# A change to a kernel

A Trainium2 kernel in Tile for eight cores. Each change is traced through the code before it is run; then its result is given, and at the end why.

## The inputs

From the reference program:

~~~python
D_MODEL = 1024
BATCH = 1
SEQ = 1024
DEPTH = 1
CHUNK = 64
D_MIX = D_MODEL
SB_HEADS = 8
SB_HEAD_DIM = 64
D_SB = SB_HEADS * SB_HEAD_DIM
CONV_GROUPS = 8
D_CONV = D_MIX - D_SB
CONV_WIDTH = 3
Q_BLOCK = 128
D_IN_PROJ = 3 * D_SB + 3 * D_CONV
PEER_HEADS = 8
N_KEYS = 128
N_EXPERTS = N_KEYS * N_KEYS
D_KEY = 256
D_HALF = D_KEY // 2
TOPK_HALF = 16
TOPK = 16
TOKEN_BLOCK = 128
EPS = 1e-6
kernel_name = "hymba_stickbreak_shortconv_peer_block"
_drawn_inputs = setup_float32
def setup_float32(seed: int = 0) -> dict:
    key = jax.random.key(0)
    ks = jax.random.split(key, 16)
    f32 = jnp.float32
    def gain(k, n):
        return (1.0 + 0.02 * jax.random.normal(k, (DEPTH, n))).astype(f32)
    return {
        "x": jax.random.normal(ks[0], (BATCH, SEQ, D_MODEL), f32),
        "norm1_g": gain(ks[1], D_MODEL),
        "w_in": jax.random.normal(ks[2], (DEPTH, D_MODEL, D_IN_PROJ), f32) * D_MODEL ** -0.5,
        "q_norm_g": gain(ks[3], SB_HEAD_DIM),
        "k_norm_g": gain(ks[4], SB_HEAD_DIM),
        "conv_w": jax.random.normal(ks[5], (DEPTH, CONV_WIDTH, D_CONV), f32) * CONV_WIDTH ** -0.5,
        "sb_out_g": gain(ks[6], D_SB),
        "conv_out_g": gain(ks[7], D_CONV),
        "w_out": jax.random.normal(ks[8], (DEPTH, D_MIX, D_MODEL), f32) * D_MIX ** -0.5,
        "norm2_g": gain(ks[9], D_MODEL),
        "peer_w_q": jax.random.normal(ks[10], (DEPTH, D_MODEL, PEER_HEADS * D_KEY), f32) * D_MODEL ** -0.5,
        "peer_sub_keys": jax.random.normal(ks[11], (DEPTH, 2, N_KEYS, D_HALF), f32) * D_HALF ** -0.5,
        "peer_u": jax.random.normal(ks[12], (DEPTH, N_EXPERTS, D_MODEL), f32) * D_MODEL ** -0.5,
        "peer_v": jax.random.normal(ks[13], (DEPTH, N_EXPERTS, D_MODEL), f32) * 0.5,
    }
def setup_float32(seed=0):
    import zlib
    import numpy as np
    out = dict(_drawn_inputs(seed))
    spreads = {}
    factors = {'q_norm_g': 11.161,
     'k_norm_g': 15.521,
     'conv_out_g': 2.81,
     'sb_out_g': 5.178,
     'norm2_g': 3.55}
    for name, (base, spread) in spreads.items():
        noise = np.random.default_rng([zlib.crc32(name.encode()), seed]).standard_normal(out[name].shape)
        drawn = base * np.exp(spread * noise) if base else spread * noise
        out[name] = __import__('jax').numpy.asarray(drawn.astype(out[name].dtype))
    for name, factor in factors.items():
        out[name] = (out[name] * factor).astype(out[name].dtype)
    return out
def setup_inputs():
    return {k: jnp.asarray(v).astype(jnp.bfloat16) for k, v in setup_float32(0).items()}
~~~

## The kernel

This version passes the check below.

~~~python
from concourse import mybir, bass
AF = mybir.ActivationFunctionType
OP = mybir.AluOpType
AX = mybir.AxisListType
BF = mybir.dt.bfloat16
F16 = mybir.dt.float16
F32 = mybir.dt.float32
I32 = mybir.dt.int32
GROUPS = [list(range(8))]
EPS = 1e-6
KB = 1024
NH = 2
TH = 512
TO = 64
BIG = 1.0e30
def input_shard_spec():
    cores = ("core_a", "core_b", "hbm")
    return {"peer_u": (None, cores, None), "peer_v": (None, cores, None)}
def kernel(tc, ins, outs):
    nc = tc.nc
    pid = nc.sync.partition_id()
    pida = nc.scalar.partition_id()
    x = ins["x"][0]
    out = outs[0][0]
    E = mybir.EngineType
    big_cm = tc.sbuf_pool(name="big", bufs=1)
    nrm_cm = tc.sbuf_pool(name="nrm", bufs=1)
    ps_cm = tc.psum_pool(name="ps", bufs=8)
    with big_cm as big, nrm_cm as nrm, ps_cm as psp:
        def bt(shape, dt, off, name):
            return big.tile(shape, dt, name=name, offset=off)
        turn = {}
        def rt(shape, dt, offs, name):
            turn[name] = turn.get(name, -1) + 1
            return bt(shape, dt, offs[turn[name] % len(offs)], name)
        def ps(shape=(128, 512), dt=F32, name="b", tag="b"):
            return psp.tile(list(shape), dt, name=name, tag=tag, bufs=3 if tag == "u" else 5)
        def bcast(dst, src, **kw):
            with tc.collective(replica_groups=GROUPS, shared_outs=[dst], sems=1) as cc:
                (r,) = cc.sems
                inc = cc.remote_dma_broadcast_einops(dst, src, remote_sem=r, **kw)
                cc.wait_inc(r, inc, acquire=[dst])
        g1t = nrm.tile([8, 128], BF, name="g1t")
        nc.scalar.dma_start(out=g1t[:], in_=ins["norm1_g"][0].rearrange("(a p) -> a p", p=128))
        xT = bt([128, 8, 1024], BF, 112 * KB, "xT")
        wraw = bt([128, 6, 8, 64], BF, 144 * KB, "wraw")
        wi = ins["w_in"][0].rearrange("(a p) (g c) -> p a g c", p=128, g=6)
        def load_x(n, d):
            nc.sync.dma_start_transpose(out=xT[:, d:d + 2, n * 512:(n + 1) * 512], in_=x[n * 512:(n + 1) * 512, d * 128:(d + 2) * 128])
        for i in range(6):
            nc.scalar.dma_start(out=wraw[:, i], in_=wi[:, :, i, bass.ds(pida * 64, 64)])
            if i < 4:
                load_x(0, 2 * i)
        pidp = nc.gpsimd.partition_id()
        gt = nrm.tile([31, 128], BF, name="gt")
        nc.vector.memset(gt[:], 0.0)
        nc.gpsimd.dma_start(out=gt[16:17, 0:64], in_=ins["q_norm_g"][:, :])
        nc.gpsimd.dma_start(out=gt[17:18, 0:64], in_=ins["k_norm_g"][:, :])
        nc.gpsimd.dma_start(out=gt[28:31, 0:64], in_=ins["conv_w"][0][:, bass.ds(pidp * 64, 64)])
        nc.gpsimd.dma_start(out=gt[0:8, :], in_=ins["norm2_g"][0].rearrange("(a p) -> a p", p=128))
        nc.gpsimd.dma_start(out=gt[8:16, 0:64], in_=ins["sb_out_g"][0].rearrange("(a p) -> a p", p=64))
        nc.gpsimd.dma_start(out=gt[8:16, 64:128], in_=ins["conv_out_g"][0].rearrange("(a p) -> a p", p=64))
        for d in range(0, 8, 2):
            load_x(1, d)
        UT = [bt([128, 8, 1024], BF, 16 * KB * e, f"UT{e}") for e in range(2)]
        def load_u(e, d):
            nc.sync.dma_start_transpose(out=UT[e][:, d:d + 2, :],
                                        in_=ins["peer_u"][0][e * 1024:(e + 1) * 1024, d * 128:(d + 2) * 128])
        wout = bt([128, 8, 1024], BF, 32 * KB, "wout")
        for d in range(0, 8, 2):
            load_u(0, d)
        kT = nrm.tile([128, 2, 128], BF, name="keysT")
        for j in range(2):
            nc.sync.dma_start_transpose(out=kT[:, j, :], in_=ins["peer_sub_keys"][0, j])
        for r in range(0, 8, 4):
            for half in range(2):
                nc.sync.dma_start(out=wout[half * 64:half * 64 + 64, r:r + 4],
                                  in_=ins["w_out"][0][half * 512 + r * 64:half * 512 + (r + 4) * 64, :].rearrange("(r p) d -> p r d", p=64))
        xoT = []
        for h in range(NH):
            t = bt([128, 8, TO], BF, (144 + h) * KB, f"xoT{h}")
            nc.sync.dma_start(out=t[:], in_=xT[:, :, bass.ds(pid * TO + h * TH, TO)])
            xoT.append(t)
        wq = nrm.tile([128, 8, 256], BF, name="wq")
        ones = nrm.tile([128, 128], BF, name="ones")
        nc.vector.memset(ones[:], 1.0)
        blk = nrm.tile([128, 128], BF, name="blk")
        nc.vector.memset(blk[:], 0.0)
        nc.vector.memset(blk[0:64, 0:64], 1.0)
        nc.vector.memset(blk[64:128, 64:128], 1.0)
        idb = nrm.tile([128, 128], BF, name="idb")
        nc.gpsimd.affine_select(out=idb[:], in_=ones[:], pattern=[[1, 128]], base=0,
                                channel_multiplier=-1, compare_op=OP.is_equal, fill=0.0)
        tri = nrm.tile([128, 128], BF, name="tri")
        nc.gpsimd.affine_select(out=tri[:], in_=ones[:], pattern=[[-1, 128]], base=0,
                                channel_multiplier=1, compare_op=OP.is_gt, fill=0.0)
        hid = nrm.tile([128, 128], BF, name="hid")
        nc.gpsimd.tensor_tensor(hid[:], tri[:], idb[:], op=OP.add)
        nc.gpsimd.tensor_scalar(hid[:], hid[:], -BIG, None, op0=OP.mult)
        idf = nrm.tile([128, 128], F32, name="idf")
        nc.gpsimd.tensor_copy(idf[:], idb[:])
        iot = nrm.tile([128, 128], I32, name="iot")
        nc.gpsimd.iota(iot[:], pattern=[[1, 128]], base=0, channel_multiplier=0)
        iotc = nrm.tile([128, 50], I32, name="iotc")
        segs = []
        off = 0
        for a in range(8):
            nb = 16 // (a + 1)
            segs.append((a, off, nb))
            nc.gpsimd.iota(iotc[:, off:off + nb], pattern=[[1, nb]], base=a * 16, channel_multiplier=0)
            off += nb
        nc.gpsimd.iota(iotc[:, off:off + 8], pattern=[[16, 8]], base=8 * 16, channel_multiplier=0)
        tail_off = off
        iotm = nrm.tile([128, 128, 16], BF, name="iotm")
        nc.gpsimd.tensor_copy(iotm[:], iot[:].unsqueeze(2).to_broadcast([128, 128, 16]))
        sel = nrm.tile([128, 4, 128], BF, name="sel")
        nc.gpsimd.memset(sel[:], 0.0)
        def fill_sel():
            nc.vector.tensor_reduce(out=sel[:, 0, 0:16], in_=idb[:].rearrange("p (r i) -> p i r", i=16), axis=AX.X, op=OP.max)
            for m in range(1, 4):
                nc.vector.tensor_copy(sel[:, m, 32 * m:32 * m + 16], sel[:, 0, 0:16])
        epsc = nrm.tile([128, 1], F32, name="epsc")
        nc.vector.memset(epsc[:], EPS)
        pre = nrm.tile([128, 1], F32, name="pre")
        nc.scalar.activation(pre[:], epsc[:], AF.Sqrt)
        warm = ps(name="warm", tag="u")
        N2 = [slice(0, 512), slice(512, 1024)]
        pj = [[ps(name=f"pj{g}{n}", tag="b" if n == 0 else "u") for n in range(2)] for g in range(3)]
        pcs = ps([128, 2, 4, 4], F32, name="pc")
        pc = [pcs[:, 0], pcs[:, 1]]
        wg = [bt([128, 8, 128], F16, (64 + 2 * g) * KB, f"wg{g}") for g in range(3)]
        sq = [bt([128, 1024], BF, (80 + 2 * d) * KB, f"sq{d}") for d in range(8)]
        g1c = nrm.tile([128, 8], F32, name="g1c")
        gc = nrm.tile([128, 31], F32, name="gc")
        gqk = nrm.tile([128, 1], F32, name="gqk")
        def project_one(n, d, g):
            nc.tensor.matmul(pj[g][n][:], wg[g][:, d, :], xT[:, d, N2[n]], start=(d == 0), stop=(d == 7))
        def project(n, d):
            for g in range(3):
                project_one(n, d, g)
        def column_squares(n):
            ds = (1, 3, 5, 6, 7) if n == 0 else range(8)
            for j in range(4):
                for d in ds:
                    c = n * 512 + j * 128
                    nc.tensor.matmul(pc[n][:, j, 0:1], sq[d][:, c:c + 128], ones[:, 0:1], start=(d == ds[0]), stop=(d == 7))
        def square_x(n, d, eng=None):
            (eng or nc.vector).tensor_tensor(sq[d][:, N2[n]], xT[:, d, N2[n]], xT[:, d, N2[n]], op=OP.mult)
        def load_phase():
            for _ in range(6):
                nc.tensor.matmul(warm[:], ones[:], ones[:, 0:1].to_broadcast([128, 512]), start=True, stop=True)
            g1p = ps([128, 8], BF, "g1p", "b")
            nc.tensor.transpose(g1p[:], g1t[:], idb[0:8, 0:8])
            nc.vector.tensor_copy(g1c[:], g1p[:])
            for i in range(6):
                nc.vector.tensor_tensor(wg[i // 2][:, :, (i % 2) * 64:(i % 2) * 64 + 64], wraw[:, i],
                                        g1c[:].unsqueeze(2).to_broadcast([128, 8, 64]), op=OP.mult)
                if 1 <= i <= 3:
                    for d in (2 * i - 2, 2 * i - 1):
                        square_x(0, d)
                    nc.vector.tensor_tensor(sq[d][:, 0:512], sq[d][:, 0:512], sq[d - 1][:, 0:512], op=OP.add)
            for d in range(8):
                project_one(0, d, 0)
            for d in (6, 7):
                nc.scalar.activation(sq[d][:, N2[0]], xT[:, d, N2[0]], AF.Square)
        def gains():
            gp = ps([128, 31], BF, "gp")
            nc.tensor.transpose(gp[:], gt[:], idb[0:31, 0:31])
            nc.vector.tensor_copy(gc[:], gp[:])
            nc.vector.scalar_tensor_tensor(gqk[0:64], gc[0:64, 16:17], 8.0, gc[0:64, 17:18], op0=OP.mult, op1=OP.mult)
            nc.gpsimd.tensor_copy(gob[:], gc[:, 8:16].unsqueeze(2).to_broadcast([128, 8, TO]))
        def rsqrt(dst, xin, tmp):
            nc.vector.tensor_scalar(dst.bitcast(I32), xin.bitcast(I32), -0.5, float(0x5f3759df), op0=OP.mult, op1=OP.add)
            for _ in range(2):
                nc.vector.scalar_tensor_tensor(tmp, dst, -0.5, xin, op0=OP.mult, op1=OP.mult)
                nc.vector.tensor_tensor(tmp, tmp, dst, op=OP.mult)
                nc.vector.scalar_tensor_tensor(dst, tmp, 1.5, dst, op0=OP.add, op1=OP.mult)
        H = slice(64, 128)
        L = slice(0, 64)
        f = []
        for n in range(2):
            o4 = 48 * KB + 8 * KB * n
            f.append(dict(
                sqk=bt([128, 512], BF, (182 + n) * KB, f"sqk{n}"),
                rr=nrm.tile([128, 3, 4], F32, name=f"rr{n}"),
                rk=nrm.tile([128, 4], F32, name=f"rk{n}"),
                wide=bt([128, 4, 2, 64], F32, o4, f"wide{n}"),
                qf=bt([64, 512], F32, o4 + 2 * KB, f"qf{n}"),
                iv=bt([64, 512], F32, o4 + 4 * KB, f"iv{n}"),
                iv2=bt([64, 512], F32, o4 + 6 * KB, f"ivq{n}"),
                q=bt([64, 512], F16, (176 + n) * KB, f"qT{n}"),
                k=bt([64, 512], F16, (178 + n) * KB, f"kN{n}"),
                vx=bt([128, 512], BF, (180 + n) * KB, f"vx{n}"),
                bc=bt([128, 512], BF, (150 + n) * KB, f"bc{n}"),
                v=bt([128, 4, 64], BF, 72 * KB + 512 * n, f"vs{n}"),
                u0=bt([128, 512], F32, 160 * KB + 8 * KB * n, f"u0{n}"),
                u=bt([128, 514], F32, 162 * KB + 8 * KB * n, f"uu{n}"),
                y=bt([128, 512], F32, 164 * KB + 8 * KB * n + 512, f"y{n}"),
                mixed=bt([128, TH], BF, (73 + n) * KB, f"mixed{n}")))
        mixed = [f[n]["mixed"] for n in range(2)]
        def squares(n):
            t = f[n]
            nc.scalar.activation(t["sqk"][:], pj[0][n][:], AF.Square)
        def pc_squares(n):
            t = f[n]
            for j in range(4):
                nc.tensor.matmul(pc[n][:, j, 1:3], t["sqk"][:, j * 128:(j + 1) * 128], blk[:, 0:128:64], start=True, stop=True)
        def evac_k(n):
            if n == 0:
                nc.vector.tensor_copy(f[n]["k"][:], pj[0][n][H])
            else:
                nc.scalar.copy(f[n]["k"][:], pj[0][n][H])
        def evac_x(n):
            nc.scalar.copy(f[n]["vx"][:], pj[1][n][:])
        def evac_b(n):
            nc.scalar.copy(f[n]["bc"][:], pj[2][n][:])
            nc.scalar.activation(f[n]["iv2"][:], f[n]["iv"][:], AF.Square)
            nc.gpsimd.tensor_tensor(f[n]["u0"][L], f[n]["vx"][H], f[n]["bc"][H], op=OP.mult)
        def evac_q(n):
            nc.scalar.activation(f[n]["qf"][:], pj[0][n][L], AF.Identity, scale=gqk[L])
        def norms(n):
            t = f[n]
            rr = t["rr"]
            rx = rr if n == 0 else nrm.tile([128, 3, 4], F32, name="rx")
            nc.vector.tensor_scalar(rx[:, 0], pc[n][:, :, 0], 1.0 / 1024, EPS, op0=OP.mult, op1=OP.add)
            for i in (1, 2):
                nc.vector.scalar_tensor_tensor(rx[:, i], rx[:, 0], 64 * EPS, pc[n][:, :, i], op0=OP.mult, op1=OP.add)
            if n == 0:
                nc.scalar.activation(rr[:], rr[:], AF.Sqrt)
                nc.vector.reciprocal(rr[:], rr[:])
                nc.scalar.activation(pre[:], epsc[:], AF.Softplus)
            else:
                rs = nrm.tile([128, 3, 4], F32, name="rs")
                rsqrt(rr[:], rx[:], rs[:])
        def spread(n):
            t = f[n]
            rr = t["rr"]
            nc.vector.tensor_copy(t["wide"][:], rr[:, 0:2].rearrange("p i j -> p j i").unsqueeze(3).to_broadcast([128, 4, 2, 64]))
            nc.vector.tensor_scalar(t["rk"][:], rr[:, 2], -1.0, None, op0=OP.mult)
        def row_spread(n):
            t = f[n]
            wide = t["wide"]
            row = ps(name="row")
            for j in range(4):
                nc.tensor.matmul(row[:, j * 128:(j + 1) * 128], wide[:, j].rearrange("p i c -> p (i c)"), idf[:], start=True, stop=True)
            t["row"] = row
        def scaled_q(n):
            t = f[n]
            nc.vector.tensor_tensor(t["q"][:], t["qf"][:], t["row"][H], op=OP.mult)
        def scaled_iv(n):
            t = f[n]
            nc.scalar.copy(t["iv"][:], t["row"][L])
        def evac_v(n):
            t = f[n]
            vp = ps([128, 4, 64], BF, "vp")
            for j in range(4):
                nc.tensor.transpose(vp[:, j, :], t["vx"][L, j * 128:(j + 1) * 128], idb[0:64, 0:64])
            nc.vector.tensor_tensor(t["v"][:], vp[:], t["rr"][:, 0].unsqueeze(2).to_broadcast([128, 4, 64]), op=OP.mult)
        def conv_a(n):
            t = f[n]
            u = t["u"]
            nc.gpsimd.tensor_tensor(u[L, 2:514], t["u0"][L], t["iv2"][:], op=OP.mult)
            if n == 0:
                nc.gpsimd.memset(u[L, 0:2], 0.0)
            else:
                nc.gpsimd.tensor_copy(u[L, 0:2], f[0]["u"][L, 512:514])
            nc.gpsimd.tensor_scalar(t["y"][L], u[L, 2:514], gc[L, 30:31], None, op0=OP.mult)
            nc.gpsimd.tensor_tensor(t["u0"][L], t["bc"][L], t["iv"][:], op=OP.mult)
        def conv_tap(n, w):
            t = f[n]
            u, y = t["u"], t["y"]
            nc.vector.scalar_tensor_tensor(y[L], u[L, w:512 + w], gc[L, 28 + w:29 + w], y[L], op0=OP.mult, op1=OP.add)
        def conv_out(n):
            t = f[n]
            nc.vector.tensor_tensor(t["mixed"][H, :], t["y"][L], t["u0"][L], op=OP.mult)
        l2 = [bt([128, 512], F32, (96 + 2 * j) * KB, f"l2{j}") for j in range(8)]
        at = [dict(S=None, z={}, cols={}, a={}, o=None) for _ in range(2)]
        def att_z(q, j):
            A = at[q]
            c0 = max(0, 128 * j - 512 * q)
            N = 512 - c0
            A["cols"][j] = (c0, N)
            diag = j >= 4 * q
            z = ps(name="z")
            nc.tensor.matmul(z[:, :N], f[j // 4]["k"][:, (j % 4) * 128:(j % 4) * 128 + 128], f[q]["q"][:, c0:512],
                             start=True, stop=not diag)
            if diag:
                nc.tensor.matmul(z[:, 0:128], idb[:], hid[:], start=False, stop=True)
            A["z"][j] = z
        def att_step(q, j):
            A = at[q]
            c0, N = A["cols"][j]
            z, S = A["z"][j], A["S"]
            sp = rt([128, 512], F16, [128 * KB, 129 * KB, 75 * KB, 76 * KB], "sp")
            nc.scalar.activation(sp[:, c0:512], z[:, :N], AF.Softplus, scale=f[j // 4]["rr"][:, 2, j % 4:j % 4 + 1])
            nc.scalar.activation(l2[j][:, :N], z[:, :N], AF.Softplus, scale=f[j // 4]["rk"][:, j % 4:j % 4 + 1])
            C = ps(name="C")
            nc.tensor.matmul(C[:, :N], tri[:], sp[:, c0:512], start=True, stop=(S is None))
            if S is not None:
                c0p = A["c0p"]
                nc.tensor.matmul(C[:, c0p - c0:N], ones[:], S[:, c0p:512], start=False, stop=True)
            if j > 0:
                S2 = rt([128, 512], BF, [131 * KB, 132 * KB, 133 * KB], "S")
                if S is None:
                    nc.vector.tensor_copy(S2[:, c0:512], sp[:, c0:512])
                else:
                    if c0p > c0:
                        nc.vector.tensor_copy(S2[:, c0:c0p], sp[:, c0:c0p])
                    nc.vector.tensor_tensor(S2[:, c0p:512], sp[:, c0p:512], S[:, c0p:512], op=OP.add)
                A["S"] = S2
                A["c0p"] = c0
            nc.vector.tensor_tensor(l2[j][:, :N], l2[j][:, :N], C[:, :N], op=OP.add)
        def att_exp(q, j):
            A = at[q]
            c0, N = A["cols"][j]
            a = rt([128, 512], BF, [134 * KB, 135 * KB, 130 * KB, 77 * KB], "a")
            nc.scalar.activation(a[:, c0:512], l2[j][:, :N], AF.Exp, scale=-1.0)
            A["a"][j] = a
        def att_o(q, j):
            A = at[q]
            c0, N = A["cols"][j]
            if A["o"] is None:
                A["o"] = ps(name="o")
            nc.tensor.matmul(A["o"][0:64, c0:512], f[j // 4]["v"][:, j % 4, :], A["a"][j][:, c0:512], start=(j == 0), stop=(j == 4 * q + 3))
        def attend(q):
            nc.vector.tensor_copy(mixed[q][0:64, :], at[q]["o"][0:64, :])
        gob = nrm.tile([128, 8, TO], BF, name="gob")
        h2T = [bt([128, 8, 8, TO], BF, (64 + 8 * h) * KB, f"h2T{h}") for h in range(NH)]
        x1n = [bt([128, 1024], F32, (176 + 4 * h) * KB, f"x1n{h}") for h in range(NH)]
        x1q = bt([128, 8, 4, 32], F32, 184 * KB, "x1p")
        nc.gpsimd.memset(x1q[:], 0.0)
        x1p = [x1q, x1q]
        po = [{} for _ in range(NH)]
        def post_send(h):
            mr = bt([128, 8, TO], BF, 137 * KB, "mr")
            bcast(mr[:], mixed[h][:].rearrange("p (s t) -> p s t", s=8), rearrange="R p S t -> S p R t")
            po[h]["mr"] = mr
        def post_square(h):
            mr = po[h]["mr"]
            msq = bt([128, 8, TO], BF, 138 * KB, "msq")
            nc.vector.tensor_tensor(msq[:], mr[:], mr[:], op=OP.mult)
            mp = ps(name="mp", tag="u" if h == 0 else "b")
            for r in range(8):
                nc.tensor.matmul(mp[:, :TO], blk[:], msq[:, r, :], start=(r == 0), stop=(r == 7))
            mg = bt([128, 8, TO], F16, 139 * KB, "mg")
            nc.vector.tensor_tensor(mg[:], mr[:], gob[:], op=OP.mult)
            po[h].update(mp=mp, mg=mg)
        def post_norm(h, inside=lambda: None):
            mp, mg = po[h]["mp"], po[h]["mg"]
            mx = bt([128, TO], F32, 152 * KB, "mx")
            ms = bt([128, TO], F32, 152 * KB + 256, "ms")
            im = nrm.tile([128, TO], F32, name="im")
            nc.vector.tensor_scalar(mx[:], mp[:, :TO], 1.0 / 512, EPS, op0=OP.mult, op1=OP.add)
            inside()
            rsqrt(im[:], mx[:], ms[:])
            mn = bt([128, 8, TO], F16, 136 * KB, "mn")
            nc.vector.tensor_tensor(mn[:], mg[:], im[:].unsqueeze(1).to_broadcast([128, 8, TO]), op=OP.mult)
            po[h]["mn"] = mn
        def post_out(h, inside=lambda: None):
            mn = po[h]["mn"]
            xp = ps([128, 8, TO], F32, name="xp", tag="u" if h == 0 else "b")
            for d in range(8):
                if d == 4:
                    inside()
                for r in range(8):
                    nc.tensor.matmul(xp[:, d, :], wout[:, r, d * 128:(d + 1) * 128], mn[:, r, :], start=(r == 0), stop=(r == 7))
            po[h]["xp"] = xp
        def post_add(h):
            xp = po[h]["xp"]
            x1 = bt([128, 8, TO], F32, 140 * KB, "x1")
            xs = bt([128, 8, TO], BF, 142 * KB, "xs")
            for dd in (slice(0, 4), slice(4, 8)):
                nc.vector.tensor_tensor(x1[:, dd], xp[:, dd], xoT[h][:, dd], op=OP.add)
                nc.vector.tensor_tensor(xs[:, dd], x1[:, dd], x1[:, dd], op=OP.mult)
            np_ = ps(name="np", tag="u" if h == 0 else "b")
            for d in range(8):
                nc.tensor.matmul(np_[:, :TO], ones[:], xs[:, d, :], start=(d == 0), stop=(d == 7))
            xg = bt([128, 8, TO], F32, 112 * KB, "xg")
            nc.vector.tensor_tensor(xg[:], x1[:], gc[:, 0:8].unsqueeze(2).to_broadcast([128, 8, TO]), op=OP.mult)
            nx = bt([128, TO], F32, 152 * KB, "nx")
            ns = bt([128, TO], F32, 152 * KB + 256, "ns")
            iv2 = nrm.tile([128, TO], F32, name="iv2")
            nc.vector.tensor_scalar(nx[:], np_[:, :TO], 1.0 / 1024, EPS, op0=OP.mult, op1=OP.add)
            rsqrt(iv2[:], nx[:], ns[:])
            ho = bt([128, 8, TO], BF, 143 * KB, "ho")
            nc.vector.tensor_tensor(ho[:], xg[:], iv2[:].unsqueeze(1).to_broadcast([128, 8, TO]), op=OP.mult)
            nc.gpsimd.tensor_copy(x1p[h][:, :, :, 0:16], x1[:].rearrange("p d (m i) -> p d m i", m=4))
            bcast(h2T[h][:], ho[:], repeat="R p a t -> S p R a t")
        def x1_natural(h):
            for n in range(2):
                xt = ps([128, 4, 128], F32, name="xt")
                for d in range(4):
                    nc.tensor.transpose(xt[:, d, :], x1p[h][:, n * 4 + d].rearrange("p m i -> p (m i)"), idf[:])
                nc.scalar.copy(x1n[h][:, N2[n]], xt[:].rearrange("p a b -> p (a b)"))
        prs = [None] * NH
        def router(h):
            qT = bt([128, 2, 512], F16, 144 * KB, "qT")
            enc = bt([128, 4, 2, 128], I32, 146 * KB, "enc")
            cand = bt([128, 4, 50], F32, 150 * KB, "cand")
            ra = bt([128, 4, 16, 16], BF, 151 * KB, "ra")
            rb = bt([128, 4, 16, 16], F32, 153 * KB, "rb")
            tmp = bt([128, 2, 128], F32, 157 * KB, "tmp")
            for m in range(2):
                qp = ps(name="qp")
                for d in range(8):
                    nc.tensor.matmul(qp[:], wq[:, d, m * 128:(m + 1) * 128], h2T[h][:, :, d, :], start=(d == 0), stop=(d == 7))
                nc.scalar.copy(qT[:, m, :], qp[:])
            vv = nrm.tile([128, 4, 2, 16], F32, name="vv")
            for t in range(4):
                spx = ps([128, 2, 128], F32, "spx")
                for j in range(2):
                    nc.tensor.matmul(spx[:, j, :], qT[:, j, t * 128:(t + 1) * 128], kT[:, j, :], start=True, stop=True)
                nc.vector.scalar_tensor_tensor(enc[:, t], spx[:].bitcast(I32), -128,
                                               iot[:].unsqueeze(1).to_broadcast([128, 2, 128]),
                                               op0=OP.bitwise_and, op1=OP.bitwise_or)
                for j in range(2):
                    ev = enc[:, t, j, :].bitcast(F32)
                    nc.vector.max(vv[:, t, j, 0:8], ev)
                    nc.vector.match_replace(tmp[:, j, :], vv[:, t, j, 0:8], ev, -3.0e38)
                    nc.vector.max(vv[:, t, j, 8:16], tmp[:, j, :])
            ii = nrm.tile([128, 4, 2, 16], I32, name="ii")
            nc.vector.tensor_scalar(ii[:], vv[:].bitcast(I32), 127, None, op0=OP.bitwise_and)
            ib = nrm.tile([128, 4, 2, 16], BF, name="ib")
            nc.vector.tensor_copy(ib[:], ii[:])
            for a, o, nb in segs:
                nc.vector.tensor_tensor(cand[:, :, o:o + nb], vv[:, :, 0, a:a + 1].to_broadcast([128, 4, nb]),
                                        vv[:, :, 1, 0:nb], op=OP.add)
            nc.vector.tensor_tensor(cand[:, :, tail_off:tail_off + 8], vv[:, :, 0, 8:16],
                                    vv[:, :, 1, 0:1].to_broadcast([128, 4, 8]), op=OP.add)
            ci = cand[:].bitcast(I32)
            nc.vector.scalar_tensor_tensor(ci, ci, -256, iotc[:].unsqueeze(1).to_broadcast([128, 4, 50]),
                                           op0=OP.bitwise_and, op1=OP.bitwise_or)
            top = nrm.tile([128, 4, 16], F32, name="top")
            for t in range(4):
                nc.vector.max(top[:, t, 0:8], cand[:, t, :])
                nc.vector.match_replace(tmp[:, 0, 0:50], top[:, t, 0:8], cand[:, t, :], -3.0e38)
                nc.vector.max(top[:, t, 8:16], tmp[:, 0, 0:50])
            pk = nrm.tile([128, 3, 4, 16], F32, name="pk")
            pos = nrm.tile([128, 4, 16], I32, name="pos")
            posb = nrm.tile([128, 4, 16], BF, name="posb")
            for j in range(2):
                if j == 0:
                    nc.vector.tensor_scalar(pos[:], top[:].bitcast(I32), 240, 4, op0=OP.bitwise_and, op1=OP.logical_shift_right)
                else:
                    nc.vector.tensor_scalar(pos[:], top[:].bitcast(I32), 15, None, op0=OP.bitwise_and)
                nc.vector.tensor_copy(posb[:], pos[:])
                for t in range(4):
                    nc.vector.tensor_tensor(ra[:, t], posb[:, t].unsqueeze(1).to_broadcast([128, 16, 16]),
                                            iotm[:, 0:16, :], op=OP.is_equal)
                    nc.vector.tensor_tensor(rb[:, t], ra[:, t], ib[:, t, j, :].unsqueeze(2).to_broadcast([128, 16, 16]), op=OP.mult)
                    nc.vector.tensor_reduce(out=pk[:, j, t, :], in_=rb[:, t].rearrange("p a k -> p k a"), axis=AX.X, op=OP.add)
            ex = nrm.tile([128, 4, 16], F32, name="ex")
            sm = nrm.tile([128, 4], F32, name="sm")
            nc.vector.tensor_tensor(ex[:], top[:], top[:, :, 0:1].to_broadcast([128, 4, 16]), op=OP.subtract)
            nc.scalar.activation(ex[:], ex[:], AF.Exp)
            nc.vector.tensor_reduce(out=sm[:], in_=ex[:], axis=AX.X, op=OP.add)
            nc.vector.reciprocal(sm[:], sm[:])
            nc.vector.tensor_tensor(pk[:, 2], ex[:], sm[:].unsqueeze(2).to_broadcast([128, 4, 16]), op=OP.mult)
            pkb = nrm.tile([128, 3, 4, 16], BF, name="pkb")
            nc.vector.tensor_copy(pkb[:], pk[:])
            pr = bt([16, 8, 3, TO], BF, 146 * KB, "prsend")
            for j in range(3):
                pp = ps([16, 512], BF, "pp")
                for t in range(4):
                    nc.tensor.transpose(pp[:, t * 128:(t + 1) * 128], pkb[:, j, t, :], idb[:])
                nc.scalar.copy(pr[:, :, j, :], pp[:].rearrange("k (s t) -> k s t", s=8))
            pb = nrm.tile([128, 3, TO], BF, name="pb", bufs=2)
            bcast(pb[:], pr[:], rearrange="R k S j t -> S (R k) j t")
            return pb
        Gr = [bt([128, 8, 16, TO], BF, (128 + 16 * h) * KB, f"Gr{h}") for h in range(NH)]
        def gates(h, pb):
            Gs = bt([128, 8, 16, TO], BF, 112 * KB, "Gs")
            gv = Gs[:].rearrange("p c i t -> p t (c i)")
            for c in range(TO // 16):
                ts = slice(c * 16, c * 16 + 16)
                A = bt([128, 128, 16], BF, (160 + 8 * (c % 2)) * KB, "ohA")
                B = bt([128, 128, 16], BF, (164 + 8 * (c % 2)) * KB, "ohB")
                nc.vector.tensor_tensor(A[:], iotm[:], pb[:, 0, ts].unsqueeze(1).to_broadcast([128, 128, 16]), op=OP.is_equal)
                nc.vector.tensor_tensor(B[:], iotm[:], pb[:, 1, ts].unsqueeze(1).to_broadcast([128, 128, 16]), op=OP.is_equal)
                nc.vector.tensor_tensor(B[:], B[:], pb[:, 2, ts].unsqueeze(1).to_broadcast([128, 128, 16]), op=OP.mult)
                for t4 in range(4):
                    g = ps([128, 4, 128], F32, "g")
                    for i in range(4):
                        t = t4 * 4 + i
                        nc.tensor.matmul(g[:, i, :], B[:, :, t], A[:, :, t], start=True, stop=True)
                    nc.scalar.copy(gv[:, c * 16 + t4 * 4:c * 16 + t4 * 4 + 4, :], g[:])
            bcast(Gr[h][:], Gs[:], rearrange="R p S i t -> S p R i t")
        W = [[bt([128, TH], BF, (80 + 16 * h + i) * KB, f"W{h}_{i}") for i in range(16)] for h in range(NH)]
        def up(h):
            for i in range(16):
                u = ps(name="u", tag="u")
                for d in range(8):
                    nc.tensor.matmul(u[:], UT[i // 8][:, d, (i % 8) * 128:(i % 8 + 1) * 128],
                                     h2T[h][:, :, d, :].rearrange("p r (m t) -> p m r t", t=16), start=(d == 0), stop=(d == 7))
                nc.scalar.activation(W[h][i][:], u[:], AF.Gelu)
        def weigh(h):
            for i in range(16):
                wv = W[h][i][:].rearrange("p (m r t) -> p m r t", m=4, r=8)
                nc.vector.tensor_tensor(wv, wv, Gr[h][:, :, i, :].rearrange("p r (m t) -> p m r t", t=16), op=OP.mult)
        def part_tile(h, m):
            return bt([128, 1024], BF, (64 + 2 * m) * KB, f"part{h}{m}")
        def down(h, m, V, part):
            for n in range(2):
                yp = ps(name=f"yp{n}", tag="u")
                for i in range(16):
                    nc.tensor.matmul(yp[:], W[h][i][:, m * 128:(m + 1) * 128], V[i // 4][:, i % 4, N2[n]],
                                     start=(i == 0), stop=(i == 15))
                if n == 0:
                    nc.scalar.copy(part[:, N2[n]], yp[:])
                else:
                    nc.vector.tensor_copy(part[:, N2[n]], yp[:])
        def total(h, m, rcv, fin):
            q = slice(32 * m, 32 * m + 16)
            for n in range(2):
                fp = ps(name="fp")
                nc.tensor.matmul(fp[:], sel[:, m, :], rcv[:, N2[n]], start=True, stop=True)
                nc.vector.tensor_tensor(fin[q, N2[n]], fp[q, :], x1n[h][q, N2[n]], op=OP.add)
        def store(h, m, fall):
            q = slice(32 * m, 32 * m + 16)
            nc.sync.dma_start(out=out[h * TH:(h + 1) * TH, :].rearrange("(r k p) d -> p k r d", p=16, k=4)[:, m], in_=fall[q])
        with tc.manual_schedule(engines={E.Activation, E.DVE, E.PE, E.Pool, E.SP}):
            load_phase()
            for d in range(8):
                square_x(1, d, nc.gpsimd)
            squares(0)
            gains()
            column_squares(0)
            pc_squares(0)
            evac_q(0)
            norms(0)
            spread(0)
            evac_k(0)
            for d in range(8):
                project_one(0, d, 1)
            evac_x(0)
            row_spread(0)
            scaled_q(0)
            scaled_iv(0)
            evac_v(0)
            for j in (3, 2, 1):
                att_z(0, j)
            att_step(0, 3)
            for d in range(4):
                project_one(0, d, 2)
            att_step(0, 2)
            att_z(0, 0)
            for d in range(4, 8):
                project_one(0, d, 2)
            att_step(0, 1)
            evac_b(0)
            conv_a(0)
            for d in range(4):
                project_one(1, d, 0)
            att_step(0, 0)
            for d in range(4, 8):
                project_one(1, d, 0)
            conv_tap(0, 1)
            conv_tap(0, 0)
            for j in (3, 2, 1, 0):
                att_exp(0, j)
            conv_out(0)
            column_squares(1)
            for j in (0, 1, 2, 3):
                att_o(0, j)
            squares(1)
            attend(0)
            post_send(0)
            for d in range(0, 8, 2):
                load_u(1, d)
            pc_squares(1)
            evac_q(1)
            evac_k(1)
            for d in range(8):
                project_one(1, d, 1)
            evac_x(1)
            norms(1)
            post_square(0)
            spread(1)
            row_spread(1)
            scaled_iv(1)
            post_norm(0, lambda: scaled_q(1))
            for j in (7, 6, 5, 4):
                att_z(1, j)
            post_out(0, lambda: att_step(1, 7))
            post_add(0)
            for d in range(8):
                project_one(1, d, 2)
            evac_v(1)
            att_step(1, 6)
            att_step(1, 5)
            att_step(1, 4)
            evac_b(1)
            nc.sync.dma_start(out=wq[:], in_=ins["peer_w_q"][0].rearrange("(a p) c -> p a c", p=128)[:, :, bass.ds(pid * 256, 256)])
            for j in (3, 2, 1, 0):
                att_z(1, j)
            for j in (3, 2, 1, 0):
                att_step(1, j)
            conv_a(1)
            for j in range(8):
                att_exp(1, j)
                att_o(1, j)
            conv_tap(1, 1)
            conv_tap(1, 0)
            conv_out(1)
            attend(1)
        x1_natural(0)
        post_send(1)
        post_square(1)
        post_norm(1)
        post_out(1)
        post_add(1)
        x1_natural(1)
        V = [bt([128, 4, 1024], BF, (32 + 8 * q) * KB, f"V{q}") for q in range(4)]
        vsrc = ins["peer_v"][0].rearrange("(g p) d -> p g d", p=128)
        with tc.manual_schedule(engines={E.SP}):
            for q in range(16):
                nc.sync.dma_start(out=V[q // 4][:, q % 4], in_=vsrc[:, q])
        fill_sel()
        pb0 = router(0)
        gates(0, pb0)
        up(0)
        pb1 = router(1)
        gates(1, pb1)
        up(1)
        weigh(0)
        weigh(1)
        part0 = bt([128, 4, 1024], BF, 64 * KB, "part0")
        rcv0 = bt([128, 4, 1024], BF, 72 * KB, "rcv0")
        for m in range(4):
            down(0, m, V, part0[:, m])
        bcast(rcv0[:], part0[:], rearrange="R (S i) m d -> S (R i) m d")
        fin0 = bt([128, 1024], BF, 16 * KB, "fin0")
        fall0 = bt([128, 8, 1024], BF, 0, "fall0")
        parts = [bt([128, 1024], BF, (18 + 2 * m) * KB, f"part1{m}") for m in range(4)]
        rcvs = [bt([128, 1024], BF, (112 + 2 * m) * KB, f"rcv1{m}") for m in range(4)]
        fins = [bt([128, 1024], BF, (120 + 2 * m) * KB, f"fin1{m}") for m in range(4)]
        fall1 = bt([128, 8, 1024], BF, 144 * KB, "fall1")
        def finish(m):
            q = slice(32 * m, 32 * m + 16)
            total(1, m, rcvs[m], fins[m])
            bcast(fall1[q], fins[m][q], repeat="R p d -> S p R d")
            store(1, m, fall1)
        for m in range(4):
            down(1, m, V, parts[m])
            bcast(rcvs[m][:], parts[m][:], rearrange="R (S i) d -> S (R i) d")
            if m == 0:
                for n in range(2):
                    fp = ps(name="fp")
                    for k in range(4):
                        nc.tensor.matmul(fp[:], sel[:, k, :], rcv0[:, k, N2[n]], start=(k == 0), stop=(k == 3))
                    nc.vector.tensor_tensor(fin0[:, N2[n]], fp[:], x1n[0][:, N2[n]], op=OP.add)
                bcast(fall0[:], fin0[:], repeat="R p d -> S p R d")
                for k in range(4):
                    store(0, k, fall0)
            else:
                finish(m - 1)
        finish(3)
~~~

## The check

Each version is built for the chip and then run in the instruction-level simulator with its race detector on. The run must end, and the outputs must be finite and agree with the reference within bounds. A version can fail by a data race, a semaphore race, a deadlock, NaN or inf, wrong values, a read of memory that it has not written, or a refusal by the build. The simulator fills memory that was never written with NaN and refuses most reads of bytes that still belong to an earlier tile. Tile gives a tile its slot at its first write; tiles of one tag take their slots in the order in which the code first writes them, while other ready work may be reordered; a deadlock over slots is found when the kernel is built. The race detector takes semaphore waits and drains, with what follows from them, as order. Queue order serves between TensorE's matmuls and transposes, except in the row-tile case below; on another engine it does not order a compute instruction's write after an earlier compute instruction's read, whatever the distance. It also counts as data races, when nothing orders them, two engines on one PSUM bank and 32-partition quadrant, reads included; two matmuls from different row tiles of one tiling mode into one bank and quadrant; and two Pool instructions in which different Q7 cores both read or both write the same 16 partitions, the cores being counted from each operand's start partition. A wait on an engine's compute instruction covers its earlier compute instructions. Most reads of SBUF or PSUM bytes last written under another tensor's name are refused, padding included.

## Change 1, to the kernel above

~~~diff
--- before.py
+++ after.py
@@ -347,8 +347,8 @@
             po[h].update(mp=mp, mg=mg)
         def post_norm(h, inside=lambda: None):
             mp, mg = po[h]["mp"], po[h]["mg"]
-            mx = bt([128, TO], F32, 152 * KB, "mx")
-            ms = bt([128, TO], F32, 152 * KB + 256, "ms")
+            mx = bt([128, TO], F32, 127 * KB, "mx")
+            ms = bt([128, TO], F32, 127 * KB + 256, "ms")
             im = nrm.tile([128, TO], F32, name="im")
             nc.vector.tensor_scalar(mx[:], mp[:, :TO], 1.0 / 512, EPS, op0=OP.mult, op1=OP.add)
             inside()
@@ -377,8 +377,8 @@
                 nc.tensor.matmul(np_[:, :TO], ones[:], xs[:, d, :], start=(d == 0), stop=(d == 7))
             xg = bt([128, 8, TO], F32, 112 * KB, "xg")
             nc.vector.tensor_tensor(xg[:], x1[:], gc[:, 0:8].unsqueeze(2).to_broadcast([128, 8, TO]), op=OP.mult)
-            nx = bt([128, TO], F32, 152 * KB, "nx")
-            ns = bt([128, TO], F32, 152 * KB + 256, "ns")
+            nx = bt([128, TO], F32, 127 * KB + 512, "nx")
+            ns = bt([128, TO], F32, 127 * KB + 768, "ns")
             iv2 = nrm.tile([128, TO], F32, name="iv2")
             nc.vector.tensor_scalar(nx[:], np_[:, :TO], 1.0 / 1024, EPS, op0=OP.mult, op1=OP.add)
             rsqrt(iv2[:], nx[:], ns[:])
@@ -394,10 +394,10 @@
                 nc.scalar.copy(x1n[h][:, N2[n]], xt[:].rearrange("p a b -> p (a b)"))
         prs = [None] * NH
         def router(h):
-            qT = bt([128, 2, 512], F16, 144 * KB, "qT")
+            qT = bt([128, 2, 512], F16, 124 * KB, "qT")
             enc = bt([128, 4, 2, 128], I32, 146 * KB, "enc")
             cand = bt([128, 4, 50], F32, 150 * KB, "cand")
-            ra = bt([128, 4, 16, 16], BF, 151 * KB, "ra")
+            ra = bt([128, 4, 16, 16], BF, 158 * KB, "ra")
             rb = bt([128, 4, 16, 16], F32, 153 * KB, "rb")
             tmp = bt([128, 2, 128], F32, 157 * KB, "tmp")
             for m in range(2):
@@ -619,10 +619,10 @@
         pb0 = router(0)
         gates(0, pb0)
         up(0)
+        weigh(0)
         pb1 = router(1)
         gates(1, pb1)
         up(1)
-        weigh(0)
         weigh(1)
         part0 = bt([128, 4, 1024], BF, 64 * KB, "part0")
         rcv0 = bt([128, 4, 1024], BF, 72 * KB, "rcv0")
~~~

### Trace

1. The diff, hunk by hunk. Hunk 1 moves mx and ms (256 bytes per partition each) from 152 KB to 127 KB and 127 KB+256. Hunk 2 moves nx and ns to 127 KB+512 and +768. Hunk 3 moves qT (2 KB) from 144 to 124 KB and ra (2 KB) from 151 to 158 KB. Hunk 4 moves `weigh(0)` ahead of `router(1)`; it touches W[0] and Gr[0]. No PSUM tag, semaphore or shape changes.

2. Which tiles hold 127 KB to 128 KB? `xT = bt([128, 8, 1024], BF, 112 * KB, "xT")` takes 8·1024·2 = 16384 bytes, so 112 to 128 KB. Row d takes 2 KB: d=0 is 112 to 114, d=3 is 118 to 120, d=7 is 126 to 128. Columns 512 to 1023 of d=7 are exactly 127 to 128 KB. All four small tiles therefore lie inside xT.

3. Is xT dead when mx is first written? In the manual schedule the order is `post_norm(0, lambda: scaled_q(1))`, then `att_z(1, j)` for j=7..4, then `post_out(0, ...)`, `post_add(0)`, and then `for d in range(8): project_one(1, d, 2)`. That loop runs `nc.tensor.matmul(pj[g][n][:], wg[g][:, d, :], xT[:, d, N2[n]], ...)` with n=1. At d=0 it reads 113 to 114 KB, at d=3 119 to 120 KB, at d=7 127 to 128 KB. The last trip reads precisely the bytes of mx, ms, nx and ns. xT is alive.

4. What does a tile placed over a live one do? The printed code gives a case: xg is at 112 KB, 8·64·4 = 2 KB, over row d=0, and `post_add(0)` writes it before `project_one(1, 0, 2)` in code order. The check would refuse these matmuls' read of bytes held by another tile, so the passing version requires xg's first write to be held until all accessors of xT have finished. This matches slots being given at the first write.

5. Does xg's hold close in the passing kernel? DVE stops at xg after x1 and xs. PE has only the np_ matmuls, which need xs, before the eight project_one matmuls. Those need wg, xT and a "u" bank, and do not need xg. mp's bank, already read by mx, can serve. PE proceeds, xT is released, and DVE resumes. That hold is harmless.

6. Does the same hold on mx close? The write is `nc.vector.tensor_scalar(mx[:], mp[:, :TO], 1.0 / 512, EPS, ...)` on DVE, in `post_norm(0)`. It needs xT released, hence project_one(1, 7, 2) finished. PE is in the set of `tc.manual_schedule(engines={E.Activation, E.DVE, E.PE, E.Pool, E.SP})`, so its order is as written. Before that matmul stands `nc.tensor.matmul(xp[:, d, :], wout[:, r, ...], mn[:, r, :], ...)`. mn is `mg * im`, im is `rsqrt(im[:], mx[:], ms[:])`, and that needs mx.

7. The cycle: mx waits for xT's release; the release waits for project_one(1, d, 2) on PE; PE stands at post_out(0) waiting for mn; mn waits for im and mx. Even an earlier obstacle exists: `scaled_q(1)` follows mx on DVE, and `att_z(1, 7)` on PE reads that q. No extra bank breaks this, since mx waits for bytes that xT holds.

8. Could the h=1 instance matter? At `post_norm(1)` xT is finished, so its addresses would be free. Only h=0 is caught, but it comes first.

9. Hunk 3: qT at 124 to 126 KB meets xT, long finished, and Gs at 112 to 128 KB. Router(1)'s qT waits for gates(0)'s broadcast, which does not need router(1). ra at 158 to 160 KB follows tmp's end (157+1) and stops where ohA begins at 160. Gr[1], 144 to 160 KB, comes after router(1). These close.

10. Hunk 4: `weigh(0)` follows `up(0)` and `gates(0, pb0)`, which write W[0] (80 to 96 KB) and Gr[0] (128 to 144 KB). Nothing between the old and new places rewrites either. It closes.

11. Weighing: the only fault found is the wait cycle of steps 6 and 7, certain because DVE and PE orders are fixed. The slot deadlock should be found when the kernel is built, before any data is compared. A less likely reading is that placement does not wait, which would give a refused read of xT; step 4 argues against it. The forecast is deadlock.

Verdict before the run: it deadlocks (chance of passing: 3 in 100).

### Result

The version deadlocked.

~~~text
concourse.bass_interp.DeadlockException: Deadlock detected!
Tile V0_989 (needed by I-995, InstDMACopy from kernel.py::617) is waiting for a slot of tag 'offset=32768 bytes=8192 bufs=1 align_bytes=32' of pool 'big' (bufs=1); live tiles on the bytes of that tag's free slots: wout_137.
Tile mx_576 (needed by I-579, InstTensorScalarPtr from kernel.py::353) is waiting for a slot of tag 'offset=130048 bytes=256 bufs=1 align_bytes=32' of pool 'big' (bufs=1); live tiles on the bytes of that tag's free slots: xT_109.
If tiles on the same bytes must be live at the same time, give one of them other bytes, for example with offset= or a larger ring window.
Core 0, ins I-580, InstTensorTensor from kernel.py::249 deadlocked waiting for instruction I-579, InstTensorScalarPtr from kernel.py::353 to start in instruction I-580
Core 0, ins I-581, InstTensorScalarPtr from kernel.py::173 deadlocked waiting for instruction I-579, InstTensorScalarPtr from kernel.py::353 to complete in instruction I-581
Core 0, ins I-581, InstTensorScalarPtr from kernel.py::173 deadlocked waiting for instruction I-580, InstTensorTensor from kernel.py::249 to start in instruction I-581
Core 0, ins I-582, InstTensorScalarPtr from kernel.py::175 deadlocked waiting for instruction I-581, InstTensorScalarPtr from kernel.py::173 to complete in instruction I-582
Core 0, ins I-582, InstTensorScalarPtr from kernel.py::175 deadlocked waiting for instruction I-579, InstTensorScalarPtr from kernel.py::353 to complete in instruction I-582
Core 0, ins I-583, InstTensorTensor from kernel.py::176 deadlocked waiting for instruction I-582, InstTensorScalarPtr from kernel.py::175 to complete in instruction I-583
Core 0, ins I-583, InstTensorTensor from kernel.py::176 deadlocked waiting for instruction I-581, InstTensorScalarPtr from kernel.py::173 to complete in instruction I-583
[cut]
~~~

## Trying a fix

Steps 3, 6 and 7 found it: mx_576 at byte 130048 is mx at 127 KB, held by xT_109, and I-579 is its write. V0_989 waits for wout, which the stalled post_out(0) still reads. mx and ms need bytes clear of xT; 152 KB is free of it.

~~~diff
--- before.py
+++ after.py
@@ -348,6 +348,6 @@
         def post_norm(h, inside=lambda: None):
             mp, mg = po[h]["mp"], po[h]["mg"]
-            mx = bt([128, TO], F32, 127 * KB, "mx")
-            ms = bt([128, TO], F32, 127 * KB + 256, "ms")
+            mx = bt([128, TO], F32, 152 * KB, "mx")
+            ms = bt([128, TO], F32, 152 * KB + 256, "ms")
             im = nrm.tile([128, TO], F32, name="im")
             nc.vector.tensor_scalar(mx[:], mp[:, :TO], 1.0 / 512, EPS, op0=OP.mult, op1=OP.add)
~~~

The 512 bytes of mx and ms end at 152.5 KB, above bc1 and below rb, and ra no longer covers them. nx and ns stay over xT, but they follow xg, which already waits there; pj21 can take the bank of mp once mx has read it. The remaining risk is a fault hidden behind this stall, in the moved qT, ra or weigh(0). Their ranges and order close on recounting, so a pass is likely. Chance of passing: 88 in 100.

The patched version passed the check.

The pass confirms the cause and shows that `nx` and `ns` over `xT` close, along with the moved `qT`, `ra` and `weigh(0)`, none of them tested alone. The patched version was not run on a chip. The patch cures the fault. It gives up the move of `mx` and `ms`, at h=1 too, where `xT` is finished. The code also shows 158 KB unused until `ra`.

## Why change 1 failed

A tile's first write waits until the live tiles on its bytes are released. The rule comes from the way Tile gives a tile its bytes, and under the manual schedule DVE and PE keep the order as written, so neither can go round the wait.

Before the change the 152 KB offset was the protection: it is clear of `xT`, which ends at 128 KB, and past `wraw`, which ends at 150 KB, and `bc`, which ends at 152 KB.

On a chip. The build stops while the instructions are being ordered, so no program exists and nothing reaches a chip.

The trace in hindsight. The forecast was right, by the real cause. Steps 3, 6 and 7 decided it, and they hold.

Step 4 inferred from `xg` that the write is held; the message confirms it by naming `mx` and `xT`. The earlier obstacle of step 7, `scaled_q(1)`, is I-580 in the message.

Steps 9 and 10 are supported by the patched version, which keeps the moved `qT`, `ra` and `weigh(0)`. It also keeps `nx` and `ns` at 127 KB+512 and +768 for both h: the hold of step 5 stays harmless with them behind `xg`. The patched version does not test step 8, on `mx` at h=1, since it has `mx` at 152 KB there too.

To carry over. When a scratch tile's fixed offset moves into a larger tile, find the larger tile's last accessor in the manual order of each engine, and check that neither it nor any instruction ahead of it depends on the scratch tile's first write.
